# A change to a kernel

A Trainium2 kernel in Tile for eight cores. Each change is traced through the code before it is run; then its result is given, and at the end why.

## The inputs

From the reference program:

~~~python
D_MODEL = 1024
BATCH = 1
SEQ = 128
DEPTH = 1
DEC_BATCH = 1
DEC_SEQ = 1024
PAST_LEN = 128
GRID_W = 64
D_RNN = 1024
N_LRU_HEADS = 4
LRU_HEAD_DIM = D_RNN // N_LRU_HEADS
LRU_C = 8.0
CONV_W = 4
CONV_LEFT = 2
CONV_RIGHT = 1
D_FNET = 512
N_FNET_GROUPS = 8
FNET_GROUP_DIM = D_FNET // N_FNET_GROUPS
N_IN = 2 * D_RNN + D_FNET + 2 * D_MODEL
D_FF = ((8 * D_MODEL + 3 * 256 - 1) // (3 * 256)) * 256
EPS = 1e-6
kernel_name = "hybrid_rglru_fnet_diffusion_step"
_drawn_inputs = setup_float32
def setup_float32(seed: int = 0) -> dict:
    key = jax.random.key(0)
    ks = jax.random.split(key, 26)
    f32 = jnp.float32
    nrm = lambda k, s, sc: jax.random.normal(k, s, f32) * sc
    u = jax.random.uniform(ks[15], (DEPTH, 2, D_RNN), f32, minval=0.9, maxval=0.999)
    a0 = u ** (1.0 / LRU_C)
    lru_lambda = jnp.log(a0) - jnp.log1p(-a0)
    return {
        "x_prompt": nrm(ks[0], (BATCH, SEQ, D_MODEL), 1.0),
        "x_sample": nrm(ks[1], (DEC_BATCH, DEC_SEQ, D_MODEL), 1.0),
        "state_lru": nrm(ks[2], (DEC_BATCH, DEPTH, 2, D_RNN), 0.5),
        "c": nrm(ks[3], (DEC_BATCH, D_MODEL), 1.0),
        "c_ctx": nrm(ks[4], (D_MODEL,), 1.0),
        "norm1_g": 1.0 + nrm(ks[5], (DEPTH, D_MODEL), 0.02),
        "norm2_g": 1.0 + nrm(ks[6], (DEPTH, D_MODEL), 0.02),
        "ada_w": nrm(ks[7], (DEPTH, D_MODEL, 6 * D_MODEL), 0.02),
        "ada_b": nrm(ks[8], (DEPTH, 6 * D_MODEL), 0.02),
        "w_in": nrm(ks[9], (DEPTH, D_MODEL, N_IN), D_MODEL ** -0.5),
        "b_in": nrm(ks[10], (DEPTH, N_IN), 0.02),
        "conv_w": nrm(ks[11], (DEPTH, CONV_W, D_RNN), CONV_W ** -0.5),
        "conv_b": nrm(ks[12], (DEPTH, D_RNN), 0.02),
        "lru_wa": nrm(ks[13], (DEPTH, 2, N_LRU_HEADS, LRU_HEAD_DIM, LRU_HEAD_DIM), LRU_HEAD_DIM ** -0.5),
        "lru_ba": nrm(ks[14], (DEPTH, 2, D_RNN), 0.02),
        "lru_wx": nrm(ks[16], (DEPTH, 2, N_LRU_HEADS, LRU_HEAD_DIM, LRU_HEAD_DIM), LRU_HEAD_DIM ** -0.5),
        "lru_bx": nrm(ks[17], (DEPTH, 2, D_RNN), 0.02),
        "lru_lambda": lru_lambda,
        "w_lru_out": nrm(ks[18], (DEPTH, D_RNN, D_MODEL), D_RNN ** -0.5),
        "w_fnet_out": nrm(ks[19], (DEPTH, D_FNET, D_MODEL), D_FNET ** -0.5),
        "w_out": nrm(ks[20], (DEPTH, D_MODEL, D_MODEL), D_MODEL ** -0.5),
        "ffn_w_in": nrm(ks[21], (DEPTH, D_MODEL, 2 * D_FF), D_MODEL ** -0.5),
        "ffn_w_out": nrm(ks[22], (DEPTH, D_FF, D_MODEL), D_FF ** -0.5),
        "final_g": 1.0 + nrm(ks[23], (D_MODEL,), 0.02),
    }
def setup_float32(seed=0):
    import zlib
    import numpy as np
    out = dict(_drawn_inputs(seed))
    spreads = {}
    factors = {'norm1_g': 4.608, 'norm2_g': 7.801, 'lru_ba': 8.0, 'lru_bx': 7.469, 'final_g': 2.907}
    for name, (base, spread) in spreads.items():
        noise = np.random.default_rng([zlib.crc32(name.encode()), seed]).standard_normal(out[name].shape)
        drawn = base * np.exp(spread * noise) if base else spread * noise
        out[name] = __import__('jax').numpy.asarray(drawn.astype(out[name].dtype))
    for name, factor in factors.items():
        out[name] = (out[name] * factor).astype(out[name].dtype)
    return out
def setup_inputs():
    return {k: jnp.asarray(v).astype(jnp.bfloat16) for k, v in setup_float32(0).items()}
~~~

## The kernel

This version passes the check below.

~~~python
import ml_dtypes
import numpy as np
from concourse import mybir
import concourse.bass as bass
from concourse.libnrt import PhysicalAddress
from concourse.replica_groups import get_dma_mask_from_physical, logical_to_physical_core_id
AF = mybir.ActivationFunctionType
OP = mybir.AluOpType
F32 = mybir.dt.float32
BF = mybir.dt.bfloat16
GROUPS = [list(range(8))]
D = 1024
EPS = 1e-6
KB = 1024
def input_shard_spec():
    ch = ("core_a", "core_b", "hbm")
    hd = ("core_a", "core_b")
    return {
        "conv_w": (None, None, ch),
        "conv_b": (None, ch),
        "lru_wa": (None, None, hd, None, "hbm"),
        "lru_wx": (None, None, hd, None, "hbm"),
        "lru_ba": (None, None, ch),
        "lru_bx": (None, None, ch),
        "lru_lambda": (None, None, ch),
        "state_lru": (None, None, None, ch),
    }
def _constants():
    c = np.zeros((128, 9, 128), np.float64)
    n = np.arange(128)
    th = 2 * np.pi * np.outer(n, n) / 128
    c[:, 0] = np.cos(th)
    c[:, 1] = -np.sin(th)
    r, w8 = n // 8, n % 8
    th = 2 * np.pi * np.outer(r, r) / 16
    same = (w8[:, None] == w8[None, :])
    c[:, 2] = np.cos(th) * same
    c[:, 3] = -np.sin(th) * same
    d = np.arange(64)
    th = 2 * np.pi * np.outer(d, d) / 64
    co, si = np.cos(th), np.sin(th)
    for o in (0, 64):
        c[:64, 4, o:o + 64], c[64:, 4, o:o + 64] = co, si
        c[:64, 5, o:o + 64], c[64:, 5, o:o + 64] = -si, co
    for b in (0, 64):
        c[b:b + 64, 6, b:b + 64] = co
        c[b:b + 64, 7, b:b + 64] = si
    c[:, 8] = np.eye(128)
    return c.reshape(128, 1152).astype(ml_dtypes.bfloat16)
def _parity():
    m = np.zeros((8, 128, 2), np.float32)
    for r in range(8):
        o = (r % 2) * 64
        m[r, o:o + 64, 0] = (128 * 64) ** -0.5
        m[r, o:o + 64, 1] = 1.0 / 256.0
    return m
def _mask(arm, src, dst):
    base = arm.logical - arm.logical % 8
    return get_dma_mask_from_physical(*[logical_to_physical_core_id(base + r, arm.node_id_4) for r in (src, dst)])
def _target(arm, rank):
    r = arm.logical % 8
    pa = PhysicalAddress.from_phys(logical_to_physical_core_id(arm.logical - r + rank, arm.node_id_4), node_id=arm.node_id_4)
    return dict(pid=pa.pnc, routing_id=pa.rid, dma_engine_mask=_mask(arm, r, rank))
def kernel(tc, ins, outs):
    nc = tc.nc
    E = mybir.EngineType
    with tc.sbuf_pool(name="small", bufs=1) as S, tc.sbuf_pool(name="big", bufs=1) as B, \
            tc.psum_pool(name="ps", bufs=6) as PS, tc.psum_pool(name="ps2", bufs=2) as PS2, \
            nc.allow_non_contiguous_dma(reason="small strided loads"), \
            tc.manual_schedule():
        _body(tc, ins, outs, S, B, PS, PS2)
def _body(tc, ins, outs, S, B, PS, PS2):
    nc = tc.nc
    pe, act, dve, pool, sp = nc.tensor, nc.scalar, nc.vector, nc.gpsimd, nc.sync
    pid = nc.partition_id()
    half = pid % 2
    SYNC = mybir.DependencyInfo(mybir.DependencyClass.Sync, mybir.DependencyReason.DATA)
    def after(later, earlier):
        tc.add_manual_dep(later.ins, earlier.ins.name, SYNC, reason="keep the DMA queues short")
    def big(shape, dt, off, name, **kw):
        return B.tile(shape, dt, offset=off, name=name, **kw)
    def bank(shape, dt=F32):
        return PS.tile(shape, dt, name="mm")
    def sbank(shape, dt=F32):
        return PS2.tile(shape, dt, name="sm")
    WL, WO, WF, XT = 132 * KB, 148 * KB, 164 * KB, 172 * KB
    aXO = 36 * KB
    aDIR = 52 * KB
    aXR = aDIR + 27648
    aXC = aXR + 2336
    aXN = 88 * KB
    aW = aXN + 18432
    aG = aW + 9216
    aWX = aG + 9216
    aDG = aWX + 2048
    aFX = aDG + 1024
    M1 = S.tile([128, 8, 4], F32, name="M1")
    M2 = S.tile([128, 8, 8], F32, name="M2")
    xg = [big([128, 8, 2, 144], BF, aDIR + 4608 * h, "xg%d" % h) for h in range(4)]
    first = tc.collective(replica_groups=GROUPS, shared_outs=[M1[:]] + [x[:] for x in xg], sems=5)
    c = first.__enter__()
    one = S.tile([128, 1], F32, name="one")
    dve.memset(one[:], 1.0)
    brows = ins["b_in"][0].rearrange("(r p) -> r p", p=128)
    V1 = S.tile([32, 128], BF, name="V1")
    V2 = S.tile([32, 128], BF, name="V2")
    dve.memset(V1[:], 0.0)
    vrow, nrow = {}, [0, 0]
    def vload(key, src, n, w=0, eng=None):
        r = nrow[w]
        (eng or pool).dma_start(out=(V1, V2)[w][r:r + n, :], in_=src)
        vrow[key] = (w, r)
        nrow[w] += n
    warm = S.tile([128, 1], F32, name="warm")
    cc = S.tile([128, 2, 8], BF, name="cc")
    act.dma_start(out=cc[:, 0, :], in_=ins["c_ctx"].rearrange("(p k) -> p k", k=8))
    act.dma_start(out=cc[:, 1, :], in_=ins["c"][0].rearrange("(p k) -> p k", k=8))
    act.activation(warm[:], one[:], AF.Tanh)
    cst = S.tile([128, 9, 128], BF, name="cst")
    const_dram = nc.inline_tensor(_constants(), name="dft_table")
    par_dram = nc.inline_tensor(_parity(), name="parity_table")
    F128r, F128i, Ar, Ai, Bre, Bim, Dr, Di, ident = [cst[:, i, :] for i in range(9)]
    xo_s = big([128, D], BF, aXO, "xo_s")
    xo_p = big([128, D], BF, aXO + 2 * KB, "xo_p")
    dve.memset(xo_p[:], 0.0)
    xn = [big([128, 2, 144], BF, aXO + 4 * KB + 576 * h, "xn%d" % h) for h in range(4)]
    aw1 = big([128, 8, 256], BF, aXO + 7 * KB, "aw1")
    aw2 = big([128, 8, 512], BF, aDIR + 18432, "aw2")
    adar = ins["ada_w"][0].rearrange("(p k) n -> p k n", k=8)
    W = big([128, 8, 576], BF, aW, "W")
    winr = ins["w_in"][0].rearrange("(k p) n -> p k n", p=128)
    wax = big([128, 2, 2, 2, 128], BF, aWX, "wax")
    def load_w(c0, n, o):
        return sp.dma_start(out=W[:, :, o:o + n], in_=winr[:, :, bass.ds(c0, n)])
    sp.dma_start(out=xo_s[:], in_=ins["x_sample"][0, bass.ds(pid * 128, 128), :])
    sp.dma_start(out=xo_p[0:16], in_=ins["x_prompt"][0, bass.ds(pid * 16, 16), :])
    sp.dma_start(out=aw1[:], in_=adar[:, :, bass.ds(pid * 256, 256)])
    sp.dma_start(out=cst[:].rearrange("p a b -> p (a b)"), in_=const_dram[:, :])
    load_w(pid * 128, 128, 0)
    vload("g1", ins["norm1_g"][0].rearrange("(k p) -> k p", p=128), 8, eng=sp)
    vload("cw", ins["conv_w"][0], 4, eng=sp)
    vload("cb", ins["conv_b"][:, :], 1, eng=sp)
    vload("ba", ins["lru_ba"][0], 2, eng=sp)
    vload("bxg", ins["lru_bx"][0], 2, eng=sp)
    vload("lam", ins["lru_lambda"][0], 2, eng=sp)
    load_w(pid * 128 + 1024, 128, 128)
    ab = S.tile([128, 768], BF, name="ab")
    dve.memset(ab[:], 0.0)
    dve.memset(V2[:], 0.0)
    vload("st", ins["state_lru"][0, 0], 2, 1, sp)
    vload("by", brows[bass.ds(pid + 8, 1)], 1, 1, sp)
    vload("bga", brows[bass.ds(pid + 20, 1)], 1, 1, sp)
    vload("bgb", brows[bass.ds(pid + 28, 1)], 1, 1, sp)
    vload("g2", ins["norm2_g"][0].rearrange("(k p) -> k p", p=128), 8, 1, sp)
    vload("fg", ins["final_g"].rearrange("(k p) -> k p", p=128), 8, 1, sp)
    bfc = nrow[1]
    sp.dma_start(out=V2[bfc:bfc + 1, 0:64], in_=ins["b_in"][:, bass.ds(pid * 64 + 2048, 64)])
    sp.dma_start(out=ab[0:1, 256:768], in_=ins["ada_b"][:, bass.ds(pid * 512 + 2048, 512)])
    pm = S.tile([128, 2], F32, name="pm")
    sp.dma_start(out=pm[:], in_=par_dram[bass.ds(pid, 1)].rearrange("o p f -> (o p) f"))
    pool.dma_start(out=ab[0:1, 0:256], in_=ins["ada_b"][:, bass.ds(pid * 256, 256)])
    vload("bx", brows[bass.ds(pid, 1)], 1)
    ones = S.tile([1, 128], BF, name="ones")
    dve.memset(ones[:], 1.0)
    onesq = S.tile([128, 128], BF, name="onesq")
    dve.memset(onesq[:], 1.0)
    mh = S.tile([128, 1], F32, name="mh")
    dve.memset(mh[:], -0.5)
    qb = S.tile([128, 1], F32, name="qb")
    dve.memset(qb[:], 0.25)
    epst = S.tile([128, 1], F32, name="epst")
    dve.memset(epst[:], EPS)
    xr = big([128, 1158], BF, aXR, "xr")
    for o, n in ((0, 2), (130, 3), (1157, 1)):
        dve.memset(xr[:, o:o + n], 0.0)
    def rsqrt(dst, src):
        dve.tensor_scalar(dst, src, 1.0 / D, EPS, OP.mult, OP.add)
        pool.tensor_tensor(dst, dst, mh[0:dst.shape[0], 0:1].to_broadcast(list(dst.shape)), OP.pow)
    jA = big([128, 512], BF, aXO + 11 * KB, "jA")
    jD = big([128, 512], BF, aXO + 13 * KB, "jD")
    ss = S.tile([128, 4], F32, name="ss")
    rs = S.tile([128, 2], F32, name="rs")
    dve.memset(ss[:], 1.0)
    th = S.tile([128, 2, 8], F32, name="th")
    act.activation(th[:], cc[:], AF.Tanh, scale=0.5)
    cs = S.tile([128, 8, 2], BF, name="cs")
    cs32 = S.tile([128, 2, 8], F32, name="cs32")
    dve.scalar_tensor_tensor(cs32[:], th[:], 1.0, cc[:], OP.add, OP.mult)
    dve.tensor_scalar_mul(cs[:].rearrange("p k v -> p v k"), cs32[:], 0.5)
    for j, (x, m) in enumerate(((xo_s, 128), (xo_p, 16))):
        a, b = x[0:m, 0:512], x[0:m, 512:1024]
        act.activation(jA[0:m], a, AF.Square, accum_out=ss[0:m, j:j + 1])
        dve.scalar_tensor_tensor(jD[0:m], b, 1.0, b, OP.mult, OP.mult, accum_out=ss[0:m, 2 + j:3 + j])
    dve.tensor_add(ss[:, 0:2], ss[:, 0:2], ss[:, 2:4])
    rsqrt(rs[:], ss[:, 0:2])
    dgs = S.tile([128, 128], BF, name="dgs")
    dgp = S.tile([128, 16], BF, name="dgp")
    dve.tensor_scalar_mul(dgs[:], ident, rs[:, 0:1])
    dve.tensor_scalar_mul(dgp[:], ident[:, 0:16], rs[:, 1:2])
    def fill(n):
        ps = bank([128, 4, 128])
        for _ in range(n):
            pe.matmul(ps[:], onesq[:], onesq[:].unsqueeze(1).to_broadcast([128, 4, 128]), start=True, stop=True)
    fill(15)
    mod1 = S.tile([128, 4], F32, name="mod1")
    mod2 = S.tile([128, 8], F32, name="mod2")
    def ada(aw, ntn, o, mod):
        ps = sbank([128, ntn, 2])
        for nt in range(ntn):
            for kt in range(8):
                pe.matmul(ps[:, nt, :], aw[:, kt, nt * 128:(nt + 1) * 128], cs[:, kt, :], start=(kt == 0), stop=False)
            pe.matmul(ps[:, nt, :], ab[:, o + nt * 128:o + (nt + 1) * 128], onesq[:, 0:2], start=False, stop=True)
        dve.tensor_copy(mod[:], ps[:].rearrange("p a b -> p (a b)"))
    ada(aw1, 2, 0, mod1)
    for h in range(4):
        ps = bank([128, 2, 144])
        for j in range(2):
            k = h * 2 + j
            pe.matmul(ps[:, j, 16:144], xo_s[:, k * 128:(k + 1) * 128], dgs[:], start=True, stop=True)
            pe.matmul(ps[:, j, 0:16], xo_p[:, k * 128:(k + 1) * 128], dgp[:], start=True, stop=True)
        if h % 2 == 0:
            act.copy(xn[h][:], ps[:])
        else:
            dve.tensor_copy(xn[h][:], ps[:])
    VT = [S.tile([128, 32], F32, name="VT%d" % w) for w in range(2)]
    def vtrans(w):
        vps = sbank([128, 32], BF)
        pe.transpose(vps[:], (V1, V2)[w][:], ident[0:32, 0:32])
        dve.tensor_copy(VT[w][:], vps[:])
    def vcol(key, n=1, o=0):
        w, r = vrow[key]
        return VT[w][:, r + o:r + o + n]
    vtrans(0)
    fill(7)
    incs = []
    pairs = [(M1, mod1, "R p f -> S p R f")] + [(o, i, "R p k t -> S p R k t") for o, i in zip(xg, xn)]
    for k, (o, i, p) in enumerate(pairs):
        incs.append(c.remote_dma_broadcast_einops(o[:], i[:], remote_sem=c.sems[k], repeat=p))
    for k, (o, i, p) in enumerate(pairs):
        c.wait_inc(c.sems[k], incs[k], acquire=[o[:]])
    first.__exit__(None, None, None)
    bulk, chained = [], [True]
    def bulk_load(out, in_):
        i = sp.dma_start(out=out, in_=in_)
        if len(bulk) < 3:
            after(i, conv_done)
        depth = 3 if len(bulk) < 12 else 2
        if len(bulk) >= 3 and chained[0]:
            after(i, bulk[-depth])
        bulk.append(i)
        return i
    load_w(pid * 128 + 2560, 128, 256)
    diag = big([128, 4, 128], BF, aDG, "diag")
    for k in range(4):
        pool.tensor_scalar_mul(diag[:, k, :], ident, vcol("cw", 1, k))
    sq = S.tile([128, 6], F32, name="sq")
    act.activation(sq[:, 0:2], vcol("lam", 2), AF.Abs)
    act.activation(sq[:, 2:4], sq[:, 0:2], AF.Exp, scale=-1.0)
    act.activation(sq[:, 4:6], sq[:, 2:4], AF.Ln, bias=1.0)
    act.activation(warm[:], one[:], AF.Tanh)
    M1v = M1[:].rearrange("p r (n v) -> p v (r n)", v=2)
    M2v = M2[:].rearrange("p r (n v) -> p v (r n)", v=2)
    G1 = S.tile([128, 2, 8], F32, name="G1")
    sh = S.tile([128, 2, 8], F32, name="sh")
    for v in range(2):
        dve.scalar_tensor_tensor(G1[:, v, :], M1v[:, v, 8:16], 1.0, vcol("g1", 8), OP.add, OP.mult)
    modp = dve.tensor_copy(sh[:], M1v[:, :, 0:8])
    after(load_w(pid * 64 + 2048, 64, 512), modp)
    for g, nm in enumerate(("lru_wa", "lru_wx")):
        for kt, hv in ((0, half), (1, 1 - half)):
            sp.dma_start(out=wax[:, kt, :, g, :], in_=ins[nm][0, :, 0, bass.ds(hv * 128, 128)].rearrange("d k n -> k d n"))
    sp.dma_start(out=aw2[:], in_=adar[:, :, bass.ds(pid * 512 + 2048, 512)])
    xnT = big([128, 8, 1152], BF, aXN, "xnT")
    for k in range(8):
        for v, sl, dl in ((0, slice(0, 16), slice(0, 128)), (1, slice(16, 144), slice(128, 1152))):
            src = xg[k // 2][:, :, k % 2, sl]
            dst = xnT[:, k, dl].rearrange("p (r t) -> p r t", r=8)
            if k in (3, 5, 7) and v == 1:
                act.activation(dst, src, AF.Identity, scale=G1[:, v, k:k + 1], bias=sh[:, v, k:k + 1])
            else:
                dve.tensor_scalar(dst, src, G1[:, v, k:k + 1], sh[:, v, k:k + 1], OP.mult, OP.add)
    s2 = S.tile([128, 2], F32, name="s2")
    mx = S.tile([128, 2], F32, name="mx")
    dve.tensor_scalar(mx[:], vcol("lam", 2), -1.0, 0.0, OP.mult, OP.max)
    dve.tensor_add(mx[:], mx[:], sq[:, 4:6])
    dve.tensor_scalar_mul(s2[:], mx[:], -4.0)
    hb = S.tile([128, 4], F32, name="hb")
    dve.tensor_scalar_mul(hb[:], vcol("ba", 4), 0.5)
    CH = ((0, 128, 0), (128, 512, 1), (640, 512, 1))
    def zmm(t, ch):
        t0, n, v = ch
        ps = bank([128, n])
        for kt in range(8):
            pe.matmul(ps[:], W[:, kt, t * 128:(t + 1) * 128], xnT[:, kt, t0:t0 + n], start=(kt == 0), stop=(kt == 7))
        return ps
    pss = [bank([128, n]) for t0, n, v in CH]
    psy = [bank([128, n]) for t0, n, v in CH]
    def zpart(t, pp, *kts):
        for kt in kts:
            for (t0, n, v), ps in zip(CH, pp):
                pe.matmul(ps[:], W[:, kt, t * 128:(t + 1) * 128], xnT[:, kt, t0:t0 + n], start=(kt == 0), stop=(kt == 7))
    xoT = S.tile([128, 8, 144], BF, name="xoT")
    def own_t(k0, k1):
        ps = sbank([128, k1 - k0, 144])
        for k in range(k0, k1):
            pe.matmul(ps[:, k - k0, 16:144], xo_s[:, k * 128:(k + 1) * 128], ident, start=True, stop=True)
            pe.matmul(ps[:, k - k0, 0:16], xo_p[:, k * 128:(k + 1) * 128], ident[:, 0:16], start=True, stop=True)
        return ps
    for h in range(4):
        zpart(0, pss, 2 * h, 2 * h + 1)
        zpart(1, psy, h)
    for j, ((t0, n, v), ps) in enumerate(zip(CH, pss)):
        o = t0 + (2 if v == 0 else 5)
        if j == 1:
            act.activation(xr[:, o:o + n], ps[:], AF.Identity, bias=vcol("bx"))
        else:
            dve.tensor_scalar_add(xr[:, o:o + n], ps[:], vcol("bx"))
    xo = big([128, 1152], BF, aXC, "xc_own")
    xp = big([128, 1152], BF, aXC + 2304, "xc_partner")
    for j, (t0, n, v) in enumerate(CH):
        o = t0 + (0 if v == 0 else 3)
        ps = bank([128, n])
        for k in range(4):
            pe.matmul(ps[:], diag[:, k, :], xr[:, o + k:o + k + n], start=(k == 0), stop=(k == 3))
        if j == 1:
            act.activation(xo[:, t0:t0 + n], ps[:], AF.Identity, bias=vcol("cb"))
        else:
            conv_done = dve.tensor_scalar_add(xo[:, t0:t0 + n], ps[:], vcol("cb"))
    with tc.collective(replica_groups=GROUPS, shared_outs=[xp[:]], sems=1, stream="pair") as c:
        for arm in tc.SwitchCoreId([mybir.EngineType.Pool]):
            t = _target(arm, (arm.logical % 8) ^ 1)
            assert t["dma_engine_mask"].bit_count() == 16
            c.remote_dma(xp[:], xo[:], remote_sem=c.sems[0], **t)
        c.wait_inc(c.sems[0], 16, acquire=[xp[:]])
    wl = big([128, 8, D], BF, WL, "wl")
    wo = big([128, 8, D], BF, WO, "wo")
    wf = big([128, 4, D], BF, WF, "wf")
    wfr = ins["w_fnet_out"][0].rearrange("(k p) n -> p k n", p=128)
    wlr = ins["w_lru_out"][0].rearrange("(k p) n -> p k n", p=128)
    wor = ins["w_out"][0].rearrange("(k p) n -> p k n", p=128)
    after(load_w(pid * 128 + 3584, 128, 384), conv_done)
    for t, r, n in ((wf, wfr, 4), (wl, wlr, 8), (wo, wor, 8)):
        for k in range(0, n, 2):
            bulk_load(t[:, k:k + 2, :], r[:, k:k + 2, :])
    ffr = ins["ffn_w_in"][0].rearrange("(k p) (u n) -> p k u n", p=128, u=2)
    fin = []
    NG = (3, 3, 3, 3, 3, 3, 2, 2)
    G0 = (0, 3, 6, 9, 12, 15, 18, 20)
    def load_fin(g):
        w = NG[g] * 128
        t = big([128, 8, 2, w], BF, G0[g] * 4 * KB, "fin%d" % g)
        for u in range(2):
            for k in (0, 4):
                n = 4
                bulk_load(t[:, k:k + n, u, :], ffr[:, k:k + n, u, G0[g] * 128:G0[g] * 128 + w])
        fin.append(t)
    for g in range(3):
        load_fin(g)
    gy = big([128, 8, 144], BF, aG, "gy")
    gat = big([128, 8, 144], BF, aG + 2304, "gat")
    gbt = big([128, 8, 144], BF, aG + 4608, "gbt")
    ft = big([128, 8, 144], BF, aG + 6912, "ft")
    def split(tl, ch):
        t0, n, v = ch
        if v == 0:
            return tl[:, :, 0:16]
        s = (t0 - 128) // 128
        return tl[:, s:s + n // 128, 16:144]
    def tok(ap, ch):
        return ap.rearrange("p (s t) -> p s t", t=16 if ch[2] == 0 else 128)
    zpart(1, psy, 4, 5)
    vtrans(1)
    zpart(1, psy, 6, 7)
    zbh = S.tile([128, 2], F32, name="zbh")
    dve.tensor_scalar_mul(zbh[:], vcol("bga", 2), 0.5)
    yx = big([128, 1152], F32, aXO + 4 * KB, "yx")
    yw = big([128, 1152], F32, aXO + 9 * KB, "yw")
    for (t0, n, v), ps in zip(CH, psy):
        dve.tensor_scalar_add(yx[:, t0:t0 + n], ps[:], vcol("by"))
    A_, GI, Q_, MU = [], [], [], []
    for d in range(2):
        o = aDIR + d * 13824
        A_.append(big([128, 1152], F32, o, "A%d" % d))
        Q_.append(big([128, 1152], F32, o + 4608, "Q%d" % d))
        GI.append(big([128, 1152], BF, o + 9216, "GI%d" % d))
        MU.append(big([128, 1152], BF, o + 11520, "MU%d" % d))
    def lru_tanh(d):
        for ch in CH:
            t0, n, v = ch
            sl = slice(t0, t0 + n)
            for g in range(2):
                ps = bank([128, n])
                for kt, src in ((0, xo), (1, xp)):
                    pe.matmul(ps[:], wax[:, kt, d, g, :], src[:, sl], start=(kt == 0), stop=(kt == 1))
                dst = A_[d] if g == 0 else GI[d]
                act.activation(dst[:, sl], ps[:], AF.Tanh, scale=0.5, bias=hb[:, 2 * g + d:2 * g + d + 1])
    def lru_act(d):
        act.activation(A_[d][:], A_[d][:], AF.Exp, scale=s2[:, d:d + 1], bias=s2[:, d:d + 1])
    def lru_in(d):
        dve.scalar_tensor_tensor(GI[d][:], GI[d][:], 1.0, xo[:], OP.add, OP.mult)
    def lru_q(d):
        dve.tensor_mul(Q_[d][:], A_[d][:], A_[d][:])
    xfT = big([64, 1152], BF, aFX, "xfT")
    def fproj(ch):
        t0, n, v = ch
        ps = bank([64, n])
        for kt in range(8):
            pe.matmul(ps[:], W[:, kt, 512:576], xnT[:, kt, t0:t0 + n], start=(kt == 0), stop=(kt == 7))
        dve.tensor_scalar_add(xfT[:, t0:t0 + n], ps[:], VT[1][0:64, bfc:bfc + 1])
    for k0, k1 in ((0, 3), (3, 6), (6, 8)):
        dve.tensor_copy(xoT[:, k0:k1, :], own_t(k0, k1)[:])
    fproj(CH[0])
    dve.tensor_mul(yw[:], yx[:], yx[:])
    dve.tensor_scalar(yw[:], yw[:], 0.044715, 1.0, OP.mult, OP.add)
    dve.tensor_mul(yw[:], yw[:], yx[:])
    pool.tensor_scalar_mul(yx[:], yx[:], 0.5)
    lru_tanh(0)
    ada(aw2, 4, 256, mod2)
    with tc.collective(replica_groups=GROUPS, shared_outs=[M2[:]], sems=1) as c:
        inc = c.remote_dma_broadcast_einops(M2[:], mod2[:], remote_sem=c.sems[0], repeat="R p f -> S p R f")
        c.wait_inc(c.sems[0], inc, acquire=[M2[:]])
    lru_act(0)
    lru_in(0)
    lru_q(0)
    lru_tanh(1)
    lru_act(1)
    xfs = big([128, 8, 64], BF, XT, "xfs")
    VTs = big([128, 16, 8, 8], BF, XT + KB, "VTs")
    U = big([128, 8, 2, 128], BF, XT + 3 * KB, "U")
    xfp = S.tile([128, 64], BF, name="xfp")
    VTp = S.tile([128, 128], BF, name="VTp")
    fproj(CH[1])
    lru_q(1)
    fproj(CH[2])
    ps_a1 = zmm(2, CH[1])
    def scan(d):
        dve.tensor_mul(GI[d][:], MU[d][:], GI[d][:])
        for sl, h0 in ((slice(0, 128), 0.0), (slice(128, 1152), vcol("st", 1, d))):
            a, b = A_[d][:, sl], GI[d][:, sl]
            if d == 1:
                a, b = a[:, ::-1], b[:, ::-1]
            dve.tensor_tensor_scan(b, a, b, h0, OP.mult, OP.add)
    def gate(t, tl, ch, ps):
        act.activation(split(tl, ch), tok(ps[:], ch), AF.Tanh, scale=0.5, bias=zbh[:, t - 2:t - 1])
    psx = sbank([128, 9, 64], BF)
    pe.transpose(psx[:, 8, :], xfT[:, 0:128], ident[0:64, 0:64])
    for j in range(8):
        pe.transpose(psx[:, j, :], xfT[:, 128 + j:1152:8], ident[0:64, 0:64])
    act.activation(MU[0][:], Q_[0][:], AF.Sqrt, scale=-0.25, bias=qb[:])
    act.activation(MU[1][:], Q_[1][:], AF.Sqrt, scale=-0.25, bias=qb[:])
    ps_a0 = zmm(2, CH[0])
    ps_a2 = zmm(2, CH[2])
    scan(0)
    lru_in(1)
    act.activation(yw[:], yw[:], AF.Tanh, scale=0.7978845608028654)
    act.copy(xfs[:], psx[:, 0:8, :])
    act.copy(xfp[:], psx[:, 8, :])
    gate(2, gat, CH[1], ps_a1)
    gate(2, gat, CH[0], ps_a0)
    yb = big([128, 1152], BF, aXO + 14 * KB - 512, "yb")
    pool.tensor_mul(yw[:], yw[:], yx[:])
    pool.tensor_add(yb[:], yw[:], yx[:])
    psv = sbank([128, 128])
    pe.matmul(psv[0:64, :], xfp[:], F128r, start=True, stop=True)
    pe.matmul(psv[64:128, :], xfp[:], F128i, start=True, stop=True)
    for h in range(2):
        ps = bank([128, 4, 128])
        for k in range(4):
            pe.matmul(ps[0:64, k, :], xfs[:, h * 4 + k, :], Ar, start=True, stop=True)
            pe.matmul(ps[64:128, k, :], xfs[:, h * 4 + k, :], Ai, start=True, stop=True)
        act.copy(VTs[:, :, :, h * 4:h * 4 + 4].rearrange("p r w j -> p j r w"),
                 ps[:].rearrange("p j (r w) -> p j r w", w=8))
    act.copy(VTp[:], psv[:])
    gate(2, gat, CH[2], ps_a2)
    gate(3, gbt, CH[0], zmm(3, CH[0]))
    B2 = cst[:, 4:6, :].rearrange("p a b -> p (a b)")
    for h in range(4):
        ps = bank([128, 2, 2, 128])
        for k in range(2):
            q = h * 2 + k
            pe.matmul(ps[:, k].rearrange("p a b -> p (a b)"),
                      VTs[:, 2 * q:2 * q + 2, :, :].rearrange("p r w j -> p (r w j)"), B2, start=True, stop=True)
        act.copy(U[:, h * 2:h * 2 + 2], ps[:])
    psp = sbank([128, 128])
    pe.matmul(psp[:], Bre, VTp[:], start=True, stop=True)
    act.activation(ft[:, :, 0:16], psp[:].rearrange("p (s t) -> p s t", t=16), AF.Copy, scale=pm[:, 0:1])
    gate(3, gbt, CH[1], zmm(3, CH[1]))
    scan(1)
    st_out = S.tile([128, 2], BF, name="st_out")
    dve.tensor_copy(st_out[:, 0:1], GI[0][:, 127:128])
    dve.tensor_copy(st_out[:, 1:2], GI[1][:, 0:1])
    dve.tensor_add(GI[0][:], GI[0][:], GI[1][:])
    dve.tensor_mul(gy[:, :, 0:16], yb[:, 0:128].rearrange("p (s t) -> p s t", t=16),
                   GI[0][:, 0:128].rearrange("p (s t) -> p s t", t=16))
    dve.tensor_mul(gy[:, :, 16:144], yb[:, 128:1152].rearrange("p (s t) -> p s t", t=128),
                   GI[0][:, 128:1152].rearrange("p (s t) -> p s t", t=128))
    for h in range(2):
        ps = bank([128, 4, 128])
        for k in range(4):
            q = h * 4 + k
            pe.matmul(ps[:, k, :], U[:, q, 0, :], Dr, start=True, stop=False)
            pe.matmul(ps[:, k, :], U[:, q, 1, :], Di, start=False, stop=True)
        if h:
            dve.tensor_scalar_mul(ft[:, h * 4:h * 4 + 4, 16:144], ps[:], pm[:, 1:2])
        else:
            act.activation(ft[:, h * 4:h * 4 + 4, 16:144], ps[:], AF.Copy, scale=pm[:, 1:2])
    gate(3, gbt, CH[2], zmm(3, CH[2]))
    act.activation(warm[:], one[:], AF.Sqrt)
    mr = S.tile([128, 8, 144], BF, name="mr")
    gar = S.tile([128, 8, 144], BF, name="gar")
    gbr = S.tile([128, 8, 144], BF, name="gbr")
    fr = S.tile([128, 8, 144], BF, name="fr")
    str_ = S.tile([128, 8, 2], BF, name="str_")
    order = ((gar, gat), (mr, gy), (fr, ft), (gbr, gbt))
    with tc.collective(replica_groups=GROUPS, shared_outs=[o[:] for o, i in order] + [str_[:]], sems=5) as c:
        incs = []
        for k, (o, i) in enumerate(order):
            incs.append(c.remote_dma_broadcast_einops(o[:], i[:], remote_sem=c.sems[k], rearrange="R p S t -> S p R t"))
        last = c.last_trigger
        incs.append(c.remote_dma_broadcast_einops(str_[:], st_out[:], remote_sem=c.sems[4], repeat="R p f -> S p R f"))
        for k, (o, i) in enumerate(order):
            c.wait_inc(c.sems[k], incs[k], acquire=[o[:]])
        c.wait_inc(c.sems[4], incs[4], acquire=[str_[:]])
    chained[0] = False
    for g in range(3, 8):
        load_fin(g)
        if g == 3:
            after(bulk[-4], last)
    fout = big([128, 22, D], BF, 88 * KB, "fout")
    for q in range(2):
        for k0 in range(0, 22, 4):
            k1 = min(k0 + 4, 22)
            bulk_load(fout[:, k0:k1, q * 512:(q + 1) * 512],
                      ins["ffn_w_out"][0, k0 * 128:k1 * 128, q * 512:(q + 1) * 512].rearrange("(k p) n -> p k n", p=128))
    EX = S.tile([128, 4, 8, 144], BF, name="EX")
    tmp2 = S.tile([128, 2, 8], F32, name="tmp2")
    for v in range(2):
        pool.tensor_scalar_add(tmp2[:, v, :], M2v[:, v, 16:24], 1.0)
        pool.tensor_mul(tmp2[:, v, :], tmp2[:, v, :], vcol("g2", 8))
    for e in range(4):
        for v, sl in ((0, slice(0, 16)), (1, slice(16, 144))):
            src = tmp2[:, v, :] if e == 2 else M2v[:, v, e * 8:(e + 1) * 8]
            n = sl.stop - sl.start
            pool.tensor_copy(EX[:, e, :, sl], src.unsqueeze(2).to_broadcast([128, 8, n]))
    gate1, shift2, scale2, gate2 = [EX[:, e] for e in range(4)]
    mb = big([128, 8, 144], BF, XT, "mb")
    mixin = big([128, 8, 144], BF, XT + 2304, "mixin")
    frp = big([128, 4, 144], BF, XT + 4608, "frp")
    G3 = ((0, 3), (3, 6), (6, 8))
    def colmm(lhs_fn, rhs_fn, nk, n0, n1, width=144):
        ps = bank([128, n1 - n0, width])
        for nt in range(n0, n1):
            for k in range(nk):
                pe.matmul(ps[:, nt - n0, :], lhs_fn(k, nt), rhs_fn(k), start=(k == 0), stop=(k == nk - 1))
        return ps
    def colmm_k(lhs_fn, rhs_fn, nk, groups, width=144):
        pss = [bank([128, n1 - n0, width]) for f, n0, n1 in groups]
        for k in range(nk):
            for (f, n0, n1), ps in zip(groups, pss):
                for nt in range(n0, n1):
                    pe.matmul(ps[:, nt - n0, :], lhs_fn(f, k, nt), rhs_fn(k), start=(k == 0 and nt == n0), stop=(k == nk - 1 and nt == n1 - 1))
        return pss
    pas = [colmm(lambda k, nt: wl[:, k, nt * 128:(nt + 1) * 128], lambda k: mr[:, k, :], 8, n0, n1) for n0, n1 in G3]
    fr2 = fr[:].rearrange("p (k two) t -> p k two t", two=2)
    dve.tensor_add(frp[:], fr2[:, :, 0, :], fr2[:, :, 1, :])
    for (n0, n1), pa in zip(G3, pas):
        dve.scalar_tensor_tensor(mixin[:, n0:n1, :], gar[:, n0:n1, :], 1.0, pa[:], OP.add, OP.mult)
    for n0, n1 in G3:
        pb = colmm(lambda k, nt: wf[:, k, nt * 128:(nt + 1) * 128], lambda k: frp[:, k, :], 4, n0, n1)
        dve.scalar_tensor_tensor(mb[:, n0:n1, :], gbr[:, n0:n1, :], 1.0, pb[:], OP.add, OP.mult)
        dve.tensor_add(mixin[:, n0:n1, :], mixin[:, n0:n1, :], mb[:, n0:n1, :])
    x1 = big([128, 8, 144], F32, WL, "x1")
    h2 = big([128, 8, 144], BF, WL + 4608, "h2")
    x1s = big([128, 8, 144], BF, WL + 13248, "x1s")
    xs = big([128, 8, 144], BF, XT, "xs")
    T1 = 80
    parts = ((0, T1), (T1, 144))
    R1 = S.tile([128, 144], F32, name="R1")
    def wo_mm(h, n0):
        c0, c1 = parts[h]
        return colmm_k(lambda f, k, nt: wo[:, k, nt * 128:(nt + 1) * 128], lambda k: mixin[:, k, c0:c1], 8,
                       ((0, n0, n0 + 4),), c1 - c0)[0]
    def x1_part(h, n0, ps):
        c0, c1 = parts[h]
        ns = slice(n0, n0 + 4)
        dve.scalar_tensor_tensor(x1[:, ns, c0:c1], ps[:], 0.5, gate1[:, ns, c0:c1], OP.mult, OP.mult)
        dve.tensor_add(x1[:, ns, c0:c1], x1[:, ns, c0:c1], xoT[:, ns, c0:c1])
        act.activation(x1s[:, ns, c0:c1], x1[:, ns, c0:c1], AF.Square)
    def sumsq(h):
        c0, c1 = parts[h]
        ps = sbank([128, c1 - c0])
        for k in range(8):
            pe.matmul(ps[:], onesq[:], x1s[:, k, c0:c1], start=(k == 0), stop=(k == 7))
        act.activation(R1[:, c0:c1], ps[:], AF.Sqrt, scale=1.0 / D, bias=epst[:])
    def xs_part(h, n0):
        c0, c1 = parts[h]
        ns = slice(n0, n0 + 4)
        dve.tensor_mul(xs[:, ns, c0:c1], x1[:, ns, c0:c1], scale2[:, ns, c0:c1])
    def h2_part(h):
        c0, c1 = parts[h]
        dve.reciprocal(R1[:, c0:c1], R1[:, c0:c1])
        for k0 in (0, 2, 4, 6):
            ks = slice(k0, k0 + 2)
            dve.tensor_mul(h2[:, ks, c0:c1], xs[:, ks, c0:c1], R1[:, c0:c1].unsqueeze(1).to_broadcast([128, 2, c1 - c0]))
            dve.tensor_add(h2[:, ks, c0:c1], h2[:, ks, c0:c1], shift2[:, ks, c0:c1])
    x1_part(0, 0, wo_mm(0, 0))
    x1_part(0, 4, wo_mm(0, 4))
    wb0, wb1 = wo_mm(1, 0), wo_mm(1, 4)
    xs_part(0, 0)
    xs_part(0, 4)
    sumsq(0)
    x1_part(1, 0, wb0)
    h2_part(0)
    x1_part(1, 4, wb1)
    fill(8)
    actt = big([128, 22, 144], BF, WL + 6912, "actt")
    ya = [[big([T1, 8, 512], BF, WO + 8 * KB * q, "ya0%d" % q) for q in range(2)]]
    def ffn(g, c0, c1, both):
        w = NG[g]
        lf = lambda u, k, nt: fin[g][:, k, u, nt * 128:(nt + 1) * 128]
        rf = lambda k: h2[:, k, c0:c1]
        if both:
            pu, pv = colmm_k(lf, rf, 8, ((0, 0, w), (1, 0, w)), c1 - c0)
        else:
            pu, = colmm_k(lf, rf, 8, ((0, 0, w),), c1 - c0)
            pv, = colmm_k(lf, rf, 8, ((1, 0, w),), c1 - c0)
        return w, pu, pv
    def swiglu(g, c0, c1, w, pu, pv):
        su = big([128, 3, 144], BF, WF + 4608, "su", bufs=2)
        act.activation(su[:, 0:w, c0:c1], pu[:], AF.Silu)
        dve.tensor_mul(actt[:, G0[g]:G0[g] + w, c0:c1], su[:, 0:w, c0:c1], pv[:])
    f0 = ffn(0, 0, T1, True)
    sumsq(1)
    act.activation(warm[:], one[:], AF.Silu)
    f1 = ffn(1, 0, T1, False)
    xs_part(1, 0)
    xs_part(1, 4)
    h2_part(1)
    swiglu(0, 0, T1, *f0)
    swiglu(1, 0, T1, *f1)
    for g in range(2):
        swiglu(g, T1, 144, *ffn(g, T1, 144, g == 0))
    for y in ya[0]:
        pool.memset(y[:], 0.0)
    for g in range(2, 8):
        swiglu(g, 0, 144, *ffn(g, 0, 144, False))
        if g == 3:
            dfg = big([128, 8, 128], BF, 14 * KB, "dfg")
            for k in range(8):
                pool.tensor_scalar_mul(dfg[:, k, :], ident, vcol("fg", 1, k))
            ya.append([big([144 - T1, 8, 512], BF, (24 + 8 * q) * KB, "ya1%d" % q) for q in range(2)])
            for y in ya[1]:
                pool.memset(y[:], 0.0)
    act.activation(warm[:], one[:], AF.Sqrt)
    ps = sbank([16, 128], BF)
    sto = S.tile([128, 2, 8], BF, name="sto")
    pool.tensor_copy(sto[:], str_[:].rearrange("p r d -> p d r"))
    pe.transpose(ps[:], sto[:].rearrange("p d r -> p (d r)"), ident)
    stt = S.tile([16, 128], BF, name="stt")
    dve.tensor_copy(stt[:], ps[:])
    sp.dma_start(out=outs[2][0, 0].rearrange("d (r p) -> (d r) p", p=128), in_=stt[:])
    x2 = big([128, 8, 144], F32, 0, "x2")
    x2s = big([128, 8, 144], BF, 4608, "x2s")
    x2b = big([128, 8, 144], BF, 6912, "x2b")
    ys = [[big([c1 - c0, 512], BF, 9216 + (2 * h + q) * KB, "ys%d%d" % (h, q)) for q in range(2)]
          for h, (c0, c1) in enumerate(parts)]
    def project(h, n0, n1):
        c0, c1 = parts[h]
        return colmm_k(lambda f, k, nt: fout[:, k, nt * 128:(nt + 1) * 128], lambda k: actt[:, k, c0:c1], 22,
                       ((0, n0, n1),), c1 - c0)[0]
    def residual(h, n0, n1, ps):
        c0, c1 = parts[h]
        ns = slice(n0, n1)
        if h == 0:
            dve.tensor_mul(x2[:, ns, c0:c1], ps[:], gate2[:, ns, c0:c1])
            dve.tensor_add(x2b[:, ns, c0:c1], x2[:, ns, c0:c1], x1[:, ns, c0:c1])
        else:
            for k in range(n0, n1):
                dve.scalar_tensor_tensor(x2b[:, k, c0:c1], ps[:, k - n0, :], M2v[:, 1, 24 + k:25 + k], x1[:, k, c0:c1],
                                         OP.mult, OP.add)
        act.activation(x2s[:, ns, c0:c1], x2b[:, ns, c0:c1], AF.Square)
    def finish_part(h):
        c0, c1 = parts[h]
        m = c1 - c0
        pt = [bank([m, 4, 128]) for _ in range(2)]
        pr = sbank([m, 1])
        for k in range(8):
            pe.matmul(pr[:], x2s[:, k, c0:c1], onesq[:, 0:1], start=(k == 0), stop=(k == 7))
        R2 = S.tile([128, 1], F32, name="R2", bufs=2)
        act.activation(R2[0:m], pr[:], AF.Sqrt, scale=1.0 / D, bias=epst[0:m])
        dve.reciprocal(R2[0:m], R2[0:m])
        for k in range(8):
            pe.matmul(pt[k // 4][:, k % 4, :], x2b[:, k, c0:c1], dfg[:, k, :], start=True, stop=True)
        act.activation(ys[h][0][:].rearrange("p (a b) -> p a b", b=128), pt[0][:], AF.Copy, scale=R2[0:m])
        dve.tensor_scalar_mul(ys[h][1][:].rearrange("p (a b) -> p a b", b=128), pt[1][:], R2[0:m])
        for arm in tc.SwitchCoreId([mybir.EngineType.Pool]):
            r = arm.logical % 8
            n = sum(_mask(arm, k, 0).bit_count() for k in range(8))
            for q in range(2):
                c.remote_dma(ya[h][q][:, r], ys[h][q][:], remote_sem=c.sems[2 * h + q], **_target(arm, 0))
            if r == 0:
                for q in range(2):
                    c.wait_inc(c.sems[2 * h + q], n, acquire=[ya[h][q][:]])
    outr = outs[1][0].rearrange("(r t) (q d) -> q t r d", t=128, q=2)
    outp = outs[0][0].rearrange("(r t) (q d) -> q t r d", t=16, q=2)
    with tc.collective(replica_groups=GROUPS, shared_outs=[y[:] for z in ya for y in z], sems=4, stream="tail") as c:
        residual(0, 0, 4, project(0, 0, 4))
        residual(0, 4, 8, project(0, 4, 8))
        ps = project(1, 0, 2)
        finish_part(0)
        residual(1, 0, 2, ps)
        for q in range(2):
            sp.dma_start(out=outr[q, 0:T1 - 16], in_=ya[0][q][16:T1])
            sp.dma_start(out=outp[q], in_=ya[0][q][0:16])
        for n0, n1 in ((2, 4), (4, 6), (6, 7), (7, 8)):
            residual(1, n0, n1, project(1, n0, n1))
        finish_part(1)
        for q in range(2):
            sp.dma_start(out=outr[q, T1 - 16:128], in_=ya[1][q][:])
~~~

## The check

Each version is built for the chip and then run in the instruction-level simulator with its race detector on. The run must end, and the outputs must be finite and agree with the reference within bounds. A version can fail by a data race, a semaphore race, a deadlock, NaN or inf, wrong values, a read of memory that it has not written, or a refusal by the build. The simulator fills memory that was never written with NaN and refuses most reads of bytes that still belong to an earlier tile. Tile gives a tile its slot at its first write; tiles of one tag take their slots in the order in which the code first writes them, while other ready work may be reordered; a deadlock over slots is found when the kernel is built.

## Change 1, to the kernel above

~~~diff
--- before.py
+++ after.py
@@ -94,10 +94,12 @@
     aWX = aG + 9216
     aDG = aWX + 2048
     aFX = aDG + 1024
-    M1 = S.tile([128, 8, 4], F32, name="M1")
     M2 = S.tile([128, 8, 8], F32, name="M2")
-    xg = [big([128, 8, 2, 144], BF, aDIR + 4608 * h, "xg%d" % h) for h in range(4)]
-    first = tc.collective(replica_groups=GROUPS, shared_outs=[M1[:]] + [x[:] for x in xg], sems=5)
+    XK = ((0, 1), (1, 2), (2, 4), (4, 6), (6, 8))
+    XS = [(k1 - k0) * 144 + 8 * (k0 == 0) for k0, k1 in XK]
+    xg = [big([128, 8, XS[i]], BF, aDIR + 16 * sum(XS[:i]), "xg%d" % i) for i in range(5)]
+    M1 = xg[0][:, :, 144:152].bitcast(F32)
+    first = tc.collective(replica_groups=GROUPS, shared_outs=[x[:] for x in xg], sems=5)
     c = first.__enter__()
     one = S.tile([128, 1], F32, name="one")
     dve.memset(one[:], 1.0)
@@ -123,9 +125,9 @@
     xo_s = big([128, D], BF, aXO, "xo_s")
     xo_p = big([128, D], BF, aXO + 2 * KB, "xo_p")
     dve.memset(xo_p[:], 0.0)
-    xn = [big([128, 2, 144], BF, aXO + 4 * KB + 576 * h, "xn%d" % h) for h in range(4)]
+    xn = [big([128, XS[i]], BF, aXO + 4 * KB + 2 * sum(XS[:i]) + 16 * (i > 0), "xn%d" % i) for i in range(5)]
     aw1 = big([128, 8, 256], BF, aXO + 7 * KB, "aw1")
-    aw2 = big([128, 8, 512], BF, aDIR + 18432, "aw2")
+    aw2 = big([128, 8, 512], BF, aDIR + 18560, "aw2")
     adar = ins["ada_w"][0].rearrange("(p k) n -> p k n", k=8)
     W = big([128, 8, 576], BF, aW, "W")
     winr = ins["w_in"][0].rearrange("(k p) n -> p k n", p=128)
@@ -202,7 +204,7 @@
         for _ in range(n):
             pe.matmul(ps[:], onesq[:], onesq[:].unsqueeze(1).to_broadcast([128, 4, 128]), start=True, stop=True)
     fill(15)
-    mod1 = S.tile([128, 4], F32, name="mod1")
+    mod1 = xn[0][:, 144:152].bitcast(F32)
     mod2 = S.tile([128, 8], F32, name="mod2")
     def ada(aw, ntn, o, mod):
         ps = sbank([128, ntn, 2])
@@ -210,7 +212,7 @@
             for kt in range(8):
                 pe.matmul(ps[:, nt, :], aw[:, kt, nt * 128:(nt + 1) * 128], cs[:, kt, :], start=(kt == 0), stop=False)
             pe.matmul(ps[:, nt, :], ab[:, o + nt * 128:o + (nt + 1) * 128], onesq[:, 0:2], start=False, stop=True)
-        dve.tensor_copy(mod[:], ps[:].rearrange("p a b -> p (a b)"))
+        dve.tensor_copy(mod, ps[:].rearrange("p a b -> p (a b)"))
     ada(aw1, 2, 0, mod1)
     for h in range(4):
         ps = bank([128, 2, 144])
@@ -218,10 +220,11 @@
             k = h * 2 + j
             pe.matmul(ps[:, j, 16:144], xo_s[:, k * 128:(k + 1) * 128], dgs[:], start=True, stop=True)
             pe.matmul(ps[:, j, 0:16], xo_p[:, k * 128:(k + 1) * 128], dgp[:], start=True, stop=True)
-        if h % 2 == 0:
-            act.copy(xn[h][:], ps[:])
+        if h == 0:
+            act.copy(xn[0][:, 0:144], ps[:, 0, :])
+            act.copy(xn[1][:], ps[:, 1, :])
         else:
-            dve.tensor_copy(xn[h][:], ps[:])
+            (dve.tensor_copy if h % 2 else act.copy)(xn[h + 1][:], ps[:].rearrange("p j t -> p (j t)"))
     VT = [S.tile([128, 32], F32, name="VT%d" % w) for w in range(2)]
     def vtrans(w):
         vps = sbank([128, 32], BF)
@@ -233,10 +236,9 @@
     vtrans(0)
     fill(7)
     incs = []
-    pairs = [(M1, mod1, "R p f -> S p R f")] + [(o, i, "R p k t -> S p R k t") for o, i in zip(xg, xn)]
-    for k, (o, i, p) in enumerate(pairs):
-        incs.append(c.remote_dma_broadcast_einops(o[:], i[:], remote_sem=c.sems[k], repeat=p))
-    for k, (o, i, p) in enumerate(pairs):
+    for k, (o, i) in enumerate(zip(xg, xn)):
+        incs.append(c.remote_dma_broadcast_einops(o[:], i[:], remote_sem=c.sems[k], repeat="R p f -> S p R f"))
+    for k, o in enumerate(xg):
         c.wait_inc(c.sems[k], incs[k], acquire=[o[:]])
     first.__exit__(None, None, None)
     bulk, chained = [], [True]
@@ -258,13 +260,14 @@
     act.activation(sq[:, 2:4], sq[:, 0:2], AF.Exp, scale=-1.0)
     act.activation(sq[:, 4:6], sq[:, 2:4], AF.Ln, bias=1.0)
     act.activation(warm[:], one[:], AF.Tanh)
-    M1v = M1[:].rearrange("p r (n v) -> p v (r n)", v=2)
+    M1v = M1.rearrange("p r (n v) -> p v r n", v=2)
     M2v = M2[:].rearrange("p r (n v) -> p v (r n)", v=2)
     G1 = S.tile([128, 2, 8], F32, name="G1")
     sh = S.tile([128, 2, 8], F32, name="sh")
     for v in range(2):
-        dve.scalar_tensor_tensor(G1[:, v, :], M1v[:, v, 8:16], 1.0, vcol("g1", 8), OP.add, OP.mult)
-    modp = dve.tensor_copy(sh[:], M1v[:, :, 0:8])
+        dve.scalar_tensor_tensor(G1[:, v, :].rearrange("p (r n) -> p r n", n=2), M1v[:, v, 4:8, :], 1.0,
+                                 vcol("g1", 8).rearrange("p (r n) -> p r n", n=2), OP.add, OP.mult)
+    modp = dve.tensor_copy(sh[:].rearrange("p v (r n) -> p v r n", n=2), M1v[:, :, 0:4, :])
     after(load_w(pid * 64 + 2048, 64, 512), modp)
     for g, nm in enumerate(("lru_wa", "lru_wx")):
         for kt, hv in ((0, half), (1, 1 - half)):
@@ -273,7 +276,9 @@
     xnT = big([128, 8, 1152], BF, aXN, "xnT")
     for k in range(8):
         for v, sl, dl in ((0, slice(0, 16), slice(0, 128)), (1, slice(16, 144), slice(128, 1152))):
-            src = xg[k // 2][:, :, k % 2, sl]
+            i = [i for i, (k0, k1) in enumerate(XK) if k0 <= k < k1][0]
+            o = (k - XK[i][0]) * 144
+            src = xg[i][:, :, o + sl.start:o + sl.stop]
             dst = xnT[:, k, dl].rearrange("p (r t) -> p r t", r=8)
             if k in (3, 5, 7) and v == 1:
                 act.activation(dst, src, AF.Identity, scale=G1[:, v, k:k + 1], bias=sh[:, v, k:k + 1])
@@ -407,15 +412,16 @@
         for kt in range(8):
             pe.matmul(ps[:], W[:, kt, 512:576], xnT[:, kt, t0:t0 + n], start=(kt == 0), stop=(kt == 7))
         dve.tensor_scalar_add(xfT[:, t0:t0 + n], ps[:], VT[1][0:64, bfc:bfc + 1])
-    for k0, k1 in ((0, 3), (3, 6), (6, 8)):
-        dve.tensor_copy(xoT[:, k0:k1, :], own_t(k0, k1)[:])
+    for k0, k1 in ((0, 3), (3, 6)):
+        act.copy(xoT[:, k0:k1, :], own_t(k0, k1)[:])
     fproj(CH[0])
+    act.copy(xoT[:, 6:8, :], own_t(6, 8)[:])
     dve.tensor_mul(yw[:], yx[:], yx[:])
     dve.tensor_scalar(yw[:], yw[:], 0.044715, 1.0, OP.mult, OP.add)
     dve.tensor_mul(yw[:], yw[:], yx[:])
     pool.tensor_scalar_mul(yx[:], yx[:], 0.5)
     lru_tanh(0)
-    ada(aw2, 4, 256, mod2)
+    ada(aw2, 4, 256, mod2[:])
     with tc.collective(replica_groups=GROUPS, shared_outs=[M2[:]], sems=1) as c:
         inc = c.remote_dma_broadcast_einops(M2[:], mod2[:], remote_sem=c.sems[0], repeat="R p f -> S p R f")
         c.wait_inc(c.sems[0], inc, acquire=[M2[:]])
@@ -546,13 +552,6 @@
     mb = big([128, 8, 144], BF, XT, "mb")
     mixin = big([128, 8, 144], BF, XT + 2304, "mixin")
     frp = big([128, 4, 144], BF, XT + 4608, "frp")
-    G3 = ((0, 3), (3, 6), (6, 8))
-    def colmm(lhs_fn, rhs_fn, nk, n0, n1, width=144):
-        ps = bank([128, n1 - n0, width])
-        for nt in range(n0, n1):
-            for k in range(nk):
-                pe.matmul(ps[:, nt - n0, :], lhs_fn(k, nt), rhs_fn(k), start=(k == 0), stop=(k == nk - 1))
-        return ps
     def colmm_k(lhs_fn, rhs_fn, nk, groups, width=144):
         pss = [bank([128, n1 - n0, width]) for f, n0, n1 in groups]
         for k in range(nk):
@@ -560,26 +559,24 @@
                 for nt in range(n0, n1):
                     pe.matmul(ps[:, nt - n0, :], lhs_fn(f, k, nt), rhs_fn(k), start=(k == 0 and nt == n0), stop=(k == nk - 1 and nt == n1 - 1))
         return pss
-    pas = [colmm(lambda k, nt: wl[:, k, nt * 128:(nt + 1) * 128], lambda k: mr[:, k, :], 8, n0, n1) for n0, n1 in G3]
-    fr2 = fr[:].rearrange("p (k two) t -> p k two t", two=2)
-    dve.tensor_add(frp[:], fr2[:, :, 0, :], fr2[:, :, 1, :])
-    for (n0, n1), pa in zip(G3, pas):
-        dve.scalar_tensor_tensor(mixin[:, n0:n1, :], gar[:, n0:n1, :], 1.0, pa[:], OP.add, OP.mult)
-    for n0, n1 in G3:
-        pb = colmm(lambda k, nt: wf[:, k, nt * 128:(nt + 1) * 128], lambda k: frp[:, k, :], 4, n0, n1)
-        dve.scalar_tensor_tensor(mb[:, n0:n1, :], gbr[:, n0:n1, :], 1.0, pb[:], OP.add, OP.mult)
-        dve.tensor_add(mixin[:, n0:n1, :], mixin[:, n0:n1, :], mb[:, n0:n1, :])
     x1 = big([128, 8, 144], F32, WL, "x1")
     h2 = big([128, 8, 144], BF, WL + 4608, "h2")
     x1s = big([128, 8, 144], BF, WL + 13248, "x1s")
     xs = big([128, 8, 144], BF, XT, "xs")
     T1 = 80
     parts = ((0, T1), (T1, 144))
+    def mm(w, src, nk, h, n0):
+        c0, c1 = parts[h]
+        return colmm_k(lambda f, k, nt: w[:, k, nt * 128:(nt + 1) * 128], lambda k: src[:, k, c0:c1], nk,
+                       ((0, n0, n0 + 4),), c1 - c0)[0]
+    def mix_a(h, n0, ps):
+        ns, cs_ = slice(n0, n0 + 4), slice(*parts[h])
+        dve.scalar_tensor_tensor(mixin[:, ns, cs_], gar[:, ns, cs_], 1.0, ps[:], OP.add, OP.mult)
+    def mix_b(h, n0, ps):
+        ns, cs_ = slice(n0, n0 + 4), slice(*parts[h])
+        dve.scalar_tensor_tensor(mb[:, ns, cs_], gbr[:, ns, cs_], 1.0, ps[:], OP.add, OP.mult)
+        dve.tensor_add(mixin[:, ns, cs_], mixin[:, ns, cs_], mb[:, ns, cs_])
     R1 = S.tile([128, 144], F32, name="R1")
-    def wo_mm(h, n0):
-        c0, c1 = parts[h]
-        return colmm_k(lambda f, k, nt: wo[:, k, nt * 128:(nt + 1) * 128], lambda k: mixin[:, k, c0:c1], 8,
-                       ((0, n0, n0 + 4),), c1 - c0)[0]
     def x1_part(h, n0, ps):
         c0, c1 = parts[h]
         ns = slice(n0, n0 + 4)
@@ -603,15 +600,23 @@
             ks = slice(k0, k0 + 2)
             dve.tensor_mul(h2[:, ks, c0:c1], xs[:, ks, c0:c1], R1[:, c0:c1].unsqueeze(1).to_broadcast([128, 2, c1 - c0]))
             dve.tensor_add(h2[:, ks, c0:c1], h2[:, ks, c0:c1], shift2[:, ks, c0:c1])
-    x1_part(0, 0, wo_mm(0, 0))
-    x1_part(0, 4, wo_mm(0, 4))
-    wb0, wb1 = wo_mm(1, 0), wo_mm(1, 4)
+    pa = [mm(wl, mr, 8, 0, 0), mm(wl, mr, 8, 0, 4), mm(wl, mr, 8, 1, 0)]
+    fr2 = fr[:].rearrange("p (k two) t -> p k two t", two=2)
+    dve.tensor_add(frp[:], fr2[:, :, 0, :], fr2[:, :, 1, :])
+    for (h, n0), ps in zip(((0, 0), (0, 4), (1, 0)), pa):
+        mix_a(h, n0, ps)
+    for h, n0 in ((0, 0), (0, 4), (1, 0)):
+        mix_b(h, n0, mm(wf, frp, 4, h, n0))
+    for n0 in (0, 4):
+        x1_part(0, n0, mm(wo, mixin, 8, 0, n0))
+    mix_a(1, 4, mm(wl, mr, 8, 1, 4))
+    mix_b(1, 4, mm(wf, frp, 4, 1, 4))
     xs_part(0, 0)
     xs_part(0, 4)
     sumsq(0)
-    x1_part(1, 0, wb0)
     h2_part(0)
-    x1_part(1, 4, wb1)
+    for n0 in (0, 4):
+        x1_part(1, n0, mm(wo, mixin, 8, 1, n0))
     fill(8)
     actt = big([128, 22, 144], BF, WL + 6912, "actt")
     ya = [[big([T1, 8, 512], BF, WO + 8 * KB * q, "ya0%d" % q) for q in range(2)]]
~~~

### Trace

1. The diff, in order.
   - `M1` stops being a tile and becomes a float32 view of the last 8 bf16 columns of `xg[0]`. There are now five `xg` tiles of widths `XS`, and `shared_outs` has five entries.
   - `xn` becomes five flat tiles, and `aw2` moves 128 bytes up.
   - `mod1` becomes a float32 view of `xn[0]`, and `ada` takes an access pattern.
   - The `xn` evacuations, the five broadcasts and five waits, and the indexing of `M1v`, `G1`, `sh` and `src` change.
   - The `xoT` evacuations move from VectorE to ScalarE, the third after `fproj(CH[0])`.
   - `colmm`, `G3` and `wo_mm` go. `mm`, `mix_a` and `mix_b` replace them, in halves of 80 and 64 columns and in a new order. Tag "mm" and the bytes at `WL` and `XT` are touched.

2. `xg` layout. `XS` = 152, 144, 288, 288, 288. A tile takes 16·XS bytes per partition, so the offsets are 0, 2432, 4736, 9344 and 13952, ending at 18560. `aw2` starts at 18560 and takes 8192, ending at 26752, below `aXR` at 27648. No overlap.

3. `xn` layout, from `aXO + 4 KB`: starts 0, 320, 608, 1184, 1760, end 2336. `xn[0]` takes 304 bytes, and the `16 * (i > 0)` term leaves room for 32-byte padding. `aw1` begins 3072 bytes in. This closes.

4. The views. Column 144 is byte 288, a multiple of 4. The row stride in `xg[0]` is 152 bf16, or 76 float32. So `M1` is [128, 8, 4] with steps 76 and 1, and `mod1` is [128, 4]. The Trainium skill's SBUF page asks for a start at a multiple of the element size, which holds.

5. Who fills `xn[0]`? `dve.tensor_copy(mod, ...)` writes columns 144 to 151, and `act.copy(xn[0][:, 0:144], ps[:, 0, :])` writes the rest. `xn[1]` takes `ps[:, 1, :]`. For h = 1, 2, 3 the 288 columns go to `xn[2]`, `xn[3]`, `xn[4]`. Every sent byte is written first, and `mod2[:]` keeps the second `ada` call valid.

6. Broadcasts. Output [128, 8, 152] against input [128, 152] under "R p f -> S p R f" is the form `M1` used. Five increments go to `c.sems[0..4]`, one per tile, and each `wait_inc` takes its own count and acquires that tile. No semaphore is shared.

7. Could the float32 halves, moved as bf16, be altered or give a NaN? Low halves may look like bf16 NaN patterns. Both ends are BF, so there is no cast and a copy moves the bits. Compute reads these columns only through `M1v`, in float32, and `src` stops at column 144. Whether the simulator inspects values carried by a DMA is not shown; a small doubt remains.

8. Indices. `M1v` is [p, v, r, n]; the old flat index was 2r+n, so 0:8 is r 0:4 and 8:16 is r 4:8. `G1` uses `4:8` and `sh` uses `0:4`, both correct; the `sh` copy has three free dims. For `src`: k=0 gives i=0, o=0; k=1 gives i=1, o=0; k=3 gives i=2, o=144; k=7 gives i=4, o=144, ending at 288. All in bounds.

9. Later tenants of `aDIR`. `A1` starts at 13824 and `Q1` spans 18432 to 23040, so `Q1` now also meets the last 128 bytes of `xg[4]`. Its first write is `lru_q(1)`, after the `xnT` reads and after `ada(aw2, ...)`. Ordered.

10. `xoT` on ScalarE. Each `own_t` tile is at most 3·144·4 = 1728 bytes, one bank, in tag "sm" with 2 slots. The third `own_t` waits for the first `act.copy`, which needs only the first `own_t`. `fproj(CH[0])` between them needs a "mm" slot, freed by the readers of earlier "mm" tiles before it. The third copy precedes `lru_tanh(0)` on ScalarE and nothing earlier waits on it. No cycle.

11. The mixing block. `mm` tiles are 4·80·4 = 1280 or 4·64·4 = 1024 bytes, one bank each. The start flag is set only at k == 0 and nt == n0. By the PSUM page of the Trainium skill that clears the bank's bits, so the other columns' first matmuls overwrite. The groups end together in `colmm_k`, so no second start lands mid-group.

12. `mixin` data. The (0,0) and (0,4) parts are complete before `mm(wo, mixin, 8, 0, ...)`; (1,0) and (1,4) before `mm(wo, mixin, 8, 1, ...)`. All eight k rows of each half are written.

13. Aliases at `XT`. `mb` and `xs` share `XT`. The last `mb` access is in `mix_b(1, 4, ...)`, which precedes `xs_part(0, 0)`. Closed.

14. Aliases at `WL`. `x1` (WL to +4608) and `x1s` (+13248 to +15552) lie inside `wl` (16 KB). `x1_part(0, n0, ...)` now stands before `mix_a(1, 4, mm(wl, mr, 8, 1, 4))`, a later read of `wl`. Does `x1` overwrite live weights? A tile's release depends on all its accessors, so the slot of `x1` opens only after that last `wl` matmul. The bytes are safe, provided the wait can be met.

15. Is that wait a deadlock? VectorE holds at the first `x1` write. PE order is wo(0,0), wo(0,4), wl(1,4), wf(1,4), `sumsq(0)`. wl(1,4) needs `mr`, `wl` and a "mm" slot. The consumers of three `pa` and three `pb` tiles all precede `x1_part` on VectorE, so only the two wo tiles stay held out of 6 slots. wl(1,4) takes a third and wf(1,4) a fourth. Neither needs `x1`. PE finishes wl(1,4), `wl` is released, `x1` gets its bytes, then `mix_a(1,4)` runs and frees its bank.

16. The remaining doubt is whether `tc.manual_schedule()` lets PE's ready matmul be placed ahead of a blocked VectorE write that precedes it in code. Its code is not printed. As stated, other ready work may be reordered, and these are different engines with no "mm" tile passed over.

17. After that, `x1s` on ScalarE follows `x1`, `sumsq(0)` follows `x1s`, and `h2_part(0)` follows `sumsq(0)`. The wo(1,·) tiles come after `sumsq(0)` on PE with free slots. `h2` is first written in `h2_part(0)`, and `actt` comes later still. `ya[0]` at `WO` is written after the last `wo` matmul.

18. Weighing. The riskiest new access is the `x1` write over `wl` before the last `wl` read in code order. It is closed by the release rule plus PE's independence from `x1`, with a residual chance of a slot deadlock at build. Second is the bf16 view of float32 bits in step 7. No other fault was found, so the forecast is that the version runs and agrees with the reference.

Verdict before the run: it passes the check (chance of passing: 62 in 100).

### Result

The version produced NaN or inf.

~~~text
concourse.bass_interp.WorkerFailure: Worker process crashed during simulation: 2 (exit code 1), 5 (exit code 1), 6 (exit code 1)
Worker 2 raised bass_rust.NonfiniteError: xn0_138 has 1 nan elements, 0.005139802631578947%
(The other workers' errors are in this exception's `raised`, and on stderr.)
~~~

## Why change 1 failed

Another version passed the same check. Against the failing version:

~~~diff
--- before.py
+++ after.py
@@ -95,9 +95,10 @@
     aDG = aWX + 2048
     aFX = aDG + 1024
     M2 = S.tile([128, 8, 8], F32, name="M2")
+    U16 = mybir.dt.uint16
     XK = ((0, 1), (1, 2), (2, 4), (4, 6), (6, 8))
     XS = [(k1 - k0) * 144 + 8 * (k0 == 0) for k0, k1 in XK]
-    xg = [big([128, 8, XS[i]], BF, aDIR + 16 * sum(XS[:i]), "xg%d" % i) for i in range(5)]
+    xg = [big([128, 8, XS[i]], BF if i else U16, aDIR + 16 * sum(XS[:i]), "xg%d" % i) for i in range(5)]
     M1 = xg[0][:, :, 144:152].bitcast(F32)
     first = tc.collective(replica_groups=GROUPS, shared_outs=[x[:] for x in xg], sems=5)
     c = first.__enter__()
@@ -125,7 +126,7 @@
     xo_s = big([128, D], BF, aXO, "xo_s")
     xo_p = big([128, D], BF, aXO + 2 * KB, "xo_p")
     dve.memset(xo_p[:], 0.0)
-    xn = [big([128, XS[i]], BF, aXO + 4 * KB + 2 * sum(XS[:i]) + 16 * (i > 0), "xn%d" % i) for i in range(5)]
+    xn = [big([128, XS[i]], BF if i else U16, aXO + 4 * KB + 2 * sum(XS[:i]) + 16 * (i > 0), "xn%d" % i) for i in range(5)]
     aw1 = big([128, 8, 256], BF, aXO + 7 * KB, "aw1")
     aw2 = big([128, 8, 512], BF, aDIR + 18560, "aw2")
     adar = ins["ada_w"][0].rearrange("(p k) n -> p k n", k=8)
@@ -221,7 +222,7 @@
             pe.matmul(ps[:, j, 16:144], xo_s[:, k * 128:(k + 1) * 128], dgs[:], start=True, stop=True)
             pe.matmul(ps[:, j, 0:16], xo_p[:, k * 128:(k + 1) * 128], dgp[:], start=True, stop=True)
         if h == 0:
-            act.copy(xn[0][:, 0:144], ps[:, 0, :])
+            act.copy(xn[0][:, 0:144].bitcast(BF), ps[:, 0, :])
             act.copy(xn[1][:], ps[:, 1, :])
         else:
             (dve.tensor_copy if h % 2 else act.copy)(xn[h + 1][:], ps[:].rearrange("p j t -> p (j t)"))
@@ -279,6 +280,7 @@
             i = [i for i, (k0, k1) in enumerate(XK) if k0 <= k < k1][0]
             o = (k - XK[i][0]) * 144
             src = xg[i][:, :, o + sl.start:o + sl.stop]
+            src = src if i else src.bitcast(BF)
             dst = xnT[:, k, dl].rearrange("p (r t) -> p r t", r=8)
             if k in (3, 5, 7) and v == 1:
                 act.activation(dst, src, AF.Identity, scale=G1[:, v, k:k + 1], bias=sh[:, v, k:k + 1])
~~~

The message reports `xn0_138` with 1 NaN element at 0.005139802631578947%, which is 1/19456. Since 128 × 152 = 19456, the tile was counted as bfloat16.

`mod1 = xn[0][:, 144:152].bitcast(F32)` puts float32 sums into a tile declared `BF`. Each float32 fills two bf16 columns. The upper half is a sane bf16. The lower half is the tail of the mantissa, and when the bits in the bf16 exponent place are all ones it reads as NaN (or infinity). There are 128 × 4 = 512 such halves per core. At about 1 in 256 that is roughly two per core if the tails are spread evenly, so some core hits one almost surely.

The first access to see it is likely the broadcast of `i[:]`; the message names no instruction. The deciding rule, that a floating-point access is scanned in its own dtype, is not printed; it follows from the element count in the message and from the repair below.

Declaring `xn[0]` and `xg[0]` as `U16` removes the floating-point view from the transfer. `.bitcast(BF)` on the `act.copy` output and on `src` restores it for compute. The bits sent are unchanged, so the repair only silences the check; the data was right.

On a chip only the checker objects: source and destination share a dtype, so by the Trainium skill's DMA page nothing casts, the default operation is a plain copy, and every compute read of those columns is float32.

The trace in hindsight. Step 7 found the place: "Low halves may look like bf16 NaN patterns." Its answer, "a copy moves the bits", holds for the chip and not for a check that counts NaN met on the way. It named that check only as "a small doubt" and did not count how often the pattern occurs. Counting 512 halves per core at about 1 in 256, over eight cores, would have shown that a hit was nearly certain, and `xn` was printed as `BF`.

Step 4 tested only the alignment and strides of the bitcast, not the dtype under which the broadcast reads it.

Step 18 called the `x1` write over `wl` the riskiest access and dropped step 7 to second place. The passing version keeps that order of `x1_part` and the later `wl` matmul, and it was built and run, so steps 14 to 16 raised no real fault. The other sums checked, of `xg`, `xn` and the `Q1` overlap, recount correctly.

To carry over. When float32 values are packed into a bf16 tile by bitcast, check under which dtype each later access, transfers included, reads those bytes, and count how many low halves could form a NaN. A tile for mixed bits that are only moved passed here once it was declared as an integer.
